# A change to a kernel

A Trainium2 kernel in Tile. Each change is traced through the code before it is run; then its result is given, and at the end why.

## The inputs

From the reference program:

~~~python
D_MODEL = 1024
BATCH = 1
SEQ = 2048
DEPTH = 1
DEC_BATCH = 8
DEC_SEQ = 1
PAST_LEN = 2048
PAGE_SIZE = 128
SSM_WIDTH = D_MODEL
SSM_GROUP = 16
SSM_GROUPS = SSM_WIDTH // SSM_GROUP
SSM_STATE = 64
SSM_CHUNK = 128
N_HEADS = 16
HEAD_DIM = D_MODEL // N_HEADS
N_KV_HEADS = 4
KV_GROUP = N_HEADS // N_KV_HEADS
ATTN_WIDTH = N_HEADS * HEAD_DIM
KV_WIDTH = N_KV_HEADS * HEAD_DIM
WINDOW = 128
ATTN_BLOCK = WINDOW
N_BUCKETS = 32
MAX_DISTANCE = WINDOW
NEG_INF = -1e30
LN_EPS = 1e-5
DEEPNORM_ALPHA = (2 * DEPTH) ** 0.25
DEEPNORM_BETA = (8 * DEPTH) ** -0.25
SPLITS = (SSM_WIDTH, SSM_WIDTH, ATTN_WIDTH, KV_WIDTH, KV_WIDTH, ATTN_WIDTH, D_MODEL, D_MODEL)
D_IN = SSM_WIDTH * 2 + ATTN_WIDTH * 2 + KV_WIDTH * 2 + D_MODEL * 2
kernel_name = "hybrid_s5_swa_gated_decoder_step"
~~~

The reference program's inputs, by name, type and shape:

~~~text
x_prompt: float32 [1, 2048, 1024]
x_sample: float32 [8, 1, 1024]
c_prompt: float32 [1, 1024]
c_sample: float32 [8, 1024]
state_ssm_re: float32 [1, 8, 64, 64]
state_ssm_im: float32 [1, 8, 64, 64]
cache_swa_k: float32 [1, 8, 128, 4, 64]
cache_swa_v: float32 [1, 8, 128, 4, 64]
w_ada: float32 [1, 1024, 3072]
b_ada: float32 [1, 3072]
w_in: float32 [1, 1024, 6656]
ssm_lambda_re: float32 [1, 64, 64]
ssm_lambda_im: float32 [1, 64, 64]
ssm_log_delta: float32 [1, 64]
ssm_b_re: float32 [1, 64, 64, 16]
ssm_b_im: float32 [1, 64, 64, 16]
ssm_c_re: float32 [1, 64, 16, 64]
ssm_c_im: float32 [1, 64, 16, 64]
ssm_d: float32 [1, 1024]
w_glu: float32 [1, 1024, 1024]
b_glu: float32 [1, 1024]
attn_sinks: float32 [1, 16]
rel_bias: float32 [32, 16]
w_branch_s: float32 [1, 1024, 1024]
w_branch_a: float32 [1, 1024, 1024]
w_out: float32 [1, 1024, 1024]
ln_g: float32 [1, 1024]
ln_b: float32 [1, 1024]
~~~

## The kernel

This version passes the check below. Parts that the changes do not touch are left out, as marked.

~~~python
import math
from contextlib import ExitStack
import numpy as np
import concourse.bass as bass
import concourse.tile as tile
from concourse import mybir
F32 = mybir.dt.float32
F32R = mybir.dt.float32r
I32 = mybir.dt.int32
AF = mybir.ActivationFunctionType
OP = mybir.AluOpType
AX = mybir.AxisListType
PSUM = bass.MemoryType.PSUM
DRAM = bass.MemoryType.DRAM
D = 1024
T = 2048
NS = 8
KT = 8
ORD = (0, 3, 1, 4, 2)
G = 64
# ... lines 21 to 31 left out
class Trunk:
    def __init__(self, tc, I, O):
        self.tc, self.nc, self.I, self.O = tc, tc.nc, I, O
    def pool(self, es, name, bufs=1, space=None):
        kw = {"space": space} if space is not None else {}
        return es.enter_context(self.tc.tile_pool(name=name, bufs=bufs, reuse_waits="tile", **kw))
    def split_w(self, parts, st=None):
# ... lines 39 to 43 left out
        hi = self.wp.tile([128, KT, 128], F32R, name="whi")
        lo = self.wp.tile([128, KT, 128], F32R, name="wlo")
        nc.scalar.copy(hi, st)
        nc.vector.tensor_tensor(lo, st, hi, op=OP.subtract)
# ... lines 48 to 52 left out
        ps = self.gp.tile([128, 512], F32, name="acc")
# ... lines 54 to 58 left out
    def chunk_k(self, ps, W, X, c, k):
        (hi, lo), (xh, xl), n = W, X[c], CH[c][1]
        for i, (w, x) in enumerate(((hi, xh), (hi, xl), (lo, xh))):
            self.nc.tensor.matmul(ps[:, :n], w[:, k, :], x[:, k, :], start=(k == 0 and i == 0), stop=(k == KT - 1 and i == 2))
    def products(self, jobs, X, nxt=None, tick=None, first=ORD):
        for i, (parts, evac, begin, end) in enumerate(jobs):
# ... lines 65 to 68 left out
            for ci, c in enumerate(ORD if i else first):
# ... lines 70 to 85 left out
    def phase_in(self):
        nc, I = self.nc, self.I
        es = self.es
        self.cp = self.pool(es, "const")
        self.wp = self.pool(es, "wts", 2)
        self.dp = self.pool(es, "scr", 1, DRAM)
        self.ev = self.pool(es, "ev", 2)
        self.xA = self.pool(es, "xA")
        self.tes = ExitStack()
        cp, dp = self.pool(self.tes, "constA"), self.dp
        self.ident = cp.tile([128, 128], F32, name="ident")
        self.cT = cp.tile([128, KT, 9], F32, name="cT")
        self.dT = cp.tile([16, G], F32, name="dT")
        self.qs = cp.tile([128, 8, NS], F32, name="qs")
        self.ks = cp.tile([128, 2, NS], F32, name="ks")
        self.zas = cp.tile([128, 8, NS], F32, name="zas")
# ... lines 102 to 106 left out
        self.vD = dp.tile([T + NS, 256], F32, name="vD")
        self.gateD = dp.tile([9, D], F32, name="gateD")
        self.biasD = dp.tile([16, 128 * 384], F32, name="biasD")
        for nm in ("zs", "gs", "ga", "ys", "pa", "m"):
            setattr(self, nm + "D", [dp.tile([128, T + NS], F32, name=f"{nm}D{i}") for i in range(8)])
        for nm in ("za", "oz"):
            setattr(self, nm + "P", [dp.tile([4, 128, T + NS], F32, name=f"{nm}P{i}") for i in range(2)])
            setattr(self, nm + "D", [getattr(self, nm + "P")[m // 4][m % 4] for m in range(8)])
# ... lines 115 to 120 left out
        with ExitStack() as pes:
            p = self.pool(pes, "p0")
            pp = self.pool(pes, "p0ps", 1, PSUM)
# ... lines 124 to 126 left out
            nc.sync.dma_start(self.ident, I["c_ident"])
# ... lines 128 to 130 left out
            pt = pp.tile([128, KT, 9], F32, name="tr", bufs=4)
            for k in range(KT):
                nc.tensor.transpose(pt[:, k, :], c9[:, k * 128:(k + 1) * 128], self.ident[:9, :9])
            nc.vector.tensor_copy(self.cT, pt)
            c32 = p.tile([128, KT, 32], F32, name="c32")
            nc.gpsimd.memset(c32, 0.0)
            nc.scalar.copy(c32[:, :, :9], pt)
            bn = p.tile([16, 128], F32, name="bn")
            nc.sync.dma_start(bn, I["b_ada"][0, :2 * D].rearrange("(k p) -> k p", p=128))
            pt = pp.tile([128, 16], F32, name="tr", bufs=4)
            nc.tensor.transpose(pt, bn, self.ident[:16, :16])
            bT = p.tile([128, 16], F32, name="bT")
            nc.vector.tensor_copy(bT, pt)
            b1 = p.tile([128, KT], F32, name="b1")
            nc.vector.tensor_scalar(b1, bT[:, KT:], 1.0, None, op0=OP.add)
            pm = pp.tile([128, 4, 128], F32, name="pm")
# ... lines 147 to 155 left out
            def ada(k):
                for q in range(KT):
                    for e in range(2):
                        n = 2 * e + q % 2
                        nc.tensor.matmul(pm[32 * n:32 * n + 32, k % 4], c32[:, q], was[k // 2][:, k % 2, e, q],
                                         start=(q < 2), stop=(q >= KT - 2), tile_position=(0, 32 * n))
                md = p.tile([128, 128], F32, name="md", bufs=2)
                nc.scalar.copy(md, pm[:, k % 4])
                pt = pp.tile([128, 4, 32], F32, name="tr", bufs=4)
                nc.tensor.transpose(pt, md, self.ident)
                for o, b, e in ((sh, bT, 0), (sc, b1, 1)):
                    nc.vector.tensor_copy(o[:, k], pt[:, 2 * e, :9])
                    nc.vector.scalar_tensor_tensor(o[:, k], pt[:, 2 * e + 1, :9], b[:, k:k + 1], o[:, k], op0=OP.add, op1=OP.add)
# ... lines 169 to 173 left out
            for ci, c in enumerate(ORD + (None,)):
                if c is not None:
                    o, n = CH[c]
                    xh = self.xA.tile([128, KT, n], F32R, name=f"hh{c}", tag=f"xh{n}", bufs=3 if n == 512 else 1)
                    xl = self.xA.tile([128, KT, n], F32R, name=f"hl{c}", tag=f"xl{n}", bufs=3 if n == 512 else 1)
# ... lines 179 to 198 left out
                for k in range(KT):
                    if c is not None:
                        while len(pts) <= min(k + (2 if ci == 0 else 0), KT - 1):
                            pt = pp.tile([128, 512], F32, name="tr", bufs=4)
                            for t in range(nt):
                                nc.tensor.transpose(pt[:, t * 128:(t + 1) * 128], xs[t][:, len(pts) * 128:(len(pts) + 1) * 128],
                                                    self.ident)
                            pts.append(pt)
                        pt = pts[k]
# ... lines 208 to 210 left out
                        nc.scalar.activation(xh[:, k, :m], pt[:, :m], AF.Identity, bias=sh[:, k, 0:1], scale=sc[:, k, 0:1])
                        if k in (2, 5):
                            nc.scalar.activation(h[:, :m], pt[:, :m], AF.Identity, bias=sh[:, k, 0:1], scale=sc[:, k, 0:1])
                        else:
                            nc.vector.tensor_scalar(h[:, :m], pt[:, :m], sc[:, k, 0:1], sh[:, k, 0:1], op0=OP.mult, op1=OP.add)
                        (nc.gpsimd if k in (0, 3, 6) else nc.vector).tensor_tensor(xl[:, k, :m], h[:, :m], xh[:, k, :m],
                                                                                  op=OP.subtract)
# ... lines 218 to 223 left out
                if ci == 1:
                    self.early = self.ev.tile([128, 512], F32, name="early", tag="ev")
                    nc.scalar.copy(self.early, acc1)
                if c == 4:
                    x = p.tile([8, D], F32, name="x", bufs=8)
                    nc.sync.dma_start(x, I["x_sample"].rearrange("b s d -> (b s) d"))
                    pt = pp.tile([128, KT, 8], F32, name="tr", bufs=4)
                    for k in range(KT):
                        nc.tensor.transpose(pt[:, k, :], x[:, k * 128:(k + 1) * 128], self.ident[:8, :8])
                    h = p.tile([128, KT, 8], F32, name="hs")
                    nc.vector.tensor_tensor(h, pt, sc[:, :, 1:9], op=OP.mult)
                    nc.vector.tensor_tensor(h, h, sh[:, :, 1:9], op=OP.add)
                    nc.vector.tensor_copy(xh[:, :, 256:264], h)
                    nc.vector.tensor_tensor(xl[:, :, 256:264], h, xh[:, :, 256:264], op=OP.subtract)
# ... lines 238 to 241 left out
    def _cmul(self, eng, o, a, b, t1, t2):
        (orr, oi), (ar, ai), (br, bi) = o, a, b
        tt = eng.tensor_tensor
        tt(t1, ar, br, op=OP.mult)
        tt(t2, ai, bi, op=OP.mult)
        tt(orr, t1, t2, op=OP.subtract)
        tt(t1, ar, bi, op=OP.mult)
        tt(t2, ai, br, op=OP.mult)
        tt(oi, t1, t2, op=OP.add)
    def _exp(self, p, out, x):
# ... lines 252 to 256 left out
        v.tensor_scalar(kf, xc, 1.4426950408889634, MG + 127.0, op0=OP.mult, op1=OP.add)
        ti = p.tile([128, G], I32, name="e_i")
        v.tensor_scalar(ti, kf.bitcast(I32), 23, None, op0=OP.logical_shift_left)
        v.tensor_scalar(kf, kf, MG + 127.0, None, op0=OP.subtract)
        r = p.tile([128, G], F32, name="e_r")
        v.scalar_tensor_tensor(r, kf, -0.693359375, xc, op0=OP.mult, op1=OP.add)
        v.scalar_tensor_tensor(r, kf, 2.12194440e-4, r, op0=OP.mult, op1=OP.add)
        co = [1.0 / math.factorial(i) for i in range(8)]
        v.tensor_scalar(xc, r, co[7], co[6], op0=OP.mult, op1=OP.add)
        for i in range(5, -1, -1):
            v.tensor_tensor(xc, xc, r, op=OP.mult)
            v.tensor_scalar(xc, xc, co[i], None, op0=OP.add)
        v.tensor_tensor(out, xc, ti.bitcast(F32), op=OP.mult)
    def ssm_prep(self):
        nc, tc, I = self.nc, self.tc, self.I
        v = nc.vector
        p, pq, pp = self.prp, self.prp, self.sps
# ... lines 274 to 287 left out
        pl = pp.tile([128, 2, G], F32, name="tr")
        for s in range(2):
            nc.tensor.transpose(pl[:, s, :], nat[:, s].rearrange("g s p -> g (s p)"), self.ident[:64, :64])
        lr, li = small("lr"), small("li")
        v.tensor_copy(lr, pl[:, 0])
        v.tensor_copy(li, pl[:, 1])
        yield
        self._exp(p, dt, dt)
        yield
# ... lines 297 to 299 left out
        yield
# ... lines 301 to 303 left out
        v.tensor_scalar(kf, th, 1.0 / (2 * math.pi), MG, op0=OP.mult, op1=OP.add)
        v.tensor_scalar(kf, kf, MG, None, op0=OP.subtract)
# ... lines 306 to 308 left out
        for cc in (c1, c2, c3):
            v.scalar_tensor_tensor(th, kf, -cc, th, op0=OP.mult, op1=OP.add)
        v.tensor_scalar(th, th, -math.pi, math.pi, op0=OP.max, op1=OP.min)
        sn, hf, cs = small("sn"), small("hf"), small("cs")
        nc.scalar.activation(sn, th, AF.Sin)
        nc.scalar.activation(hf, th, AF.Sin, scale=0.5)
        v.tensor_tensor(cs, hf, hf, op=OP.mult)
        v.tensor_scalar(cs, cs, -2.0, 1.0, op0=OP.mult, op1=OP.add)
        ar, ai = small("ar"), small("ai")
        v.tensor_tensor(ar, mag, cs, op=OP.mult)
        v.tensor_tensor(ai, mag, sn, op=OP.mult)
        yield
        t1, t2 = small("t1"), small("t2")
        nr, den = small("nr"), small("den")
        v.tensor_scalar(nr, ar, -1.0, None, op0=OP.add)
        v.tensor_tensor(den, lr, lr, op=OP.mult)
        v.tensor_tensor(t1, li, li, op=OP.mult)
        v.tensor_tensor(den, den, t1, op=OP.add)
        v.reciprocal(den, den)
        cr, ci = small("cr"), small("ci")
        v.tensor_tensor(t1, nr, lr, op=OP.mult)
        v.tensor_tensor(t2, ai, li, op=OP.mult)
        v.tensor_tensor(t1, t1, t2, op=OP.add)
        v.tensor_tensor(cr, t1, den, op=OP.mult)
        v.tensor_tensor(t1, ai, lr, op=OP.mult)
        v.tensor_tensor(t2, nr, li, op=OP.mult)
        v.tensor_tensor(t1, t1, t2, op=OP.subtract)
        v.tensor_tensor(ci, t1, den, op=OP.mult)
        crs, cis = signed("crs", cr, "dt"), signed("cis", ci, "lr")
        yield
# ... lines 339 to 342 left out
        e = (cs, sn)
        for i in range(3):
            n = (small(f"ec{i}", ("e_x", "hf", "nr")[i]), small(f"es{i}", ("e_r", "th", "den")[i]))
            self._cmul(v, n, e, e, t1, t2)
            e = n
        e8 = e
        for i in range(4):
            tg = (("e_x", "e_r"), ("hf", "th"), ("e_x", "e_r"), ("mag", "li"))[i]
            n = (small(f"fc{i}", tg[0]), small(f"fs{i}", tg[1]))
            self._cmul(v, n, e, e, t1, t2)
            e = n
        e128 = e
        yield
# ... lines 356 to 360 left out
        for k in range(2, 9):
            h = k // 2
            self._cmul(v, (pw[:, 0, k, :], pw[:, 1, k, :]), (pw[:, 0, h, :], pw[:, 1, h, :]),
                       (pw[:, 0, k - h, :], pw[:, 1, k - h, :]), t1, t2)
        yield
        hn = p.tile([64, NS, 2, 64], F32, name="hn", tag="pk", bufs=2)
        nc.sync.dma_start(hn[:, :, 0, :], I["state_ssm_re"][0].rearrange("b g p -> g b p"))
        nc.sync.dma_start(hn[:, :, 1, :], I["state_ssm_im"][0].rearrange("b g p -> g b p"))
        ph = pp.tile([128, NS, G], F32, name="tr")
        for b in range(NS):
            nc.tensor.transpose(ph[:, b, :], hn[:, b].rearrange("g s p -> g (s p)"), self.ident[:64, :64])
        hold = p.tile([128, G, NS], F32, name="hold")
        v.tensor_copy(hold, ph.rearrange("p b g -> p g b"))
        hs = p.tile([128, G, NS], F32, name="hs", tag="bn")
        v.tensor_scalar(hs[0:64], hold[64:128], -1.0, None, op0=OP.mult)
        v.tensor_copy(hs[64:128], hold[0:64])
        ah = p.tile([128, G, NS], F32, name="ah")
        v.tensor_tensor(ah, hold, ar[:, :, None].to_broadcast([128, G, NS]), op=OP.mult)
        v.tensor_tensor(hs, hs, ai[:, :, None].to_broadcast([128, G, NS]), op=OP.mult)
        v.tensor_tensor(ah, ah, hs, op=OP.add)
        yield
        dn = p.tile([64, 16], F32, name="dn")
        nc.sync.dma_start(dn, I["ssm_d"][0].rearrange("(g c) -> g c", c=16))
        pd = pp.tile([16, G], F32, name="tr")
        nc.tensor.transpose(pd, dn, self.ident[:64, :64])
# ... lines 386 to 389 left out
        yield
        def fetch(qd):
            gs = slice(qd * 16, qd * 16 + 16)
# ... lines 393 to 405 left out
        for qd in range(4):
            g0 = qd * 16
            gs = slice(g0, g0 + 16)
# ... lines 409 to 418 left out
            v.tensor_tensor(pk[:, :, oBB:oBB + 16], q1, q2, op=OP.add)
            v.tensor_tensor(q1, bn[:, 1], bc(crs), op=OP.mult)
            v.tensor_tensor(q2, bn[:, 0], bc(ci), op=OP.mult)
            v.tensor_tensor(pk[:, :, oBBs:oBBs + 16], q1, q2, op=OP.subtract)
            yield
            pc = pp.tile([128, 2, 2, 128], F32, name="tr")
            for s in range(2):
                for q in range(2):
                    nc.tensor.transpose(pc[:, s, q, :], cn[:, s, q, :], self.ident)
# ... lines 428 to 439 left out
            yield
            for oC, oS, e, first in ((oC1, oS1, e8, 1), (oC2, oS2, e128, 0)):
                if first:
# ... lines 443 to 449 left out
                lv = 1 if first else 2
                while lv < 16:
                    if first:
# ... lines 453 to 466 left out
                v.tensor_tensor(q1, q1, q2, op=OP.add)
                v.tensor_scalar(q1, q1, -0.5, 1.5, op0=OP.mult, op1=OP.add)
# ... lines 469 to 471 left out
                if not first:
                    v.tensor_scalar(pk[:, :, oN2:oN2 + 16], S, -1.0, None, op0=OP.mult)
                yield
            nc.sync.dma_start(self.packD[qd], pk)
            yield
    def u_job(self, up, m):
# ... lines 478 to 483 left out
        def evac(c, ps):
# ... lines 485 to 487 left out
            nc.scalar.copy(u[:, :, 8 + o // 8:8 + (o + n) // 8], ps[:, :n].rearrange("p (n j) -> p j n", j=8))
            if c == 4:
                nc.scalar.copy(u[:, 0, 0:8], ps[:, 256:264])
                nc.scalar.copy(u[:, 7, 264:272], ps[:, 256:264])
# ... lines 492 to 505 left out
    def kq_job(self, m):
        nc = self.nc
        def evac(c, ps):
            o, n = CH[c]
            z = self.ev.tile([128, 512], F32, name="kq", tag="ev")
            nc.scalar.copy(z[:, :n], ps[:, :n])
            n -= n % 256
            nc.scalar.dma_start((self.kD[m] if m < 2 else self.qD[(m - 2) // 4][(m - 2) % 4])[:, o:o + n], z[:, :n])
            if c == 4:
                nc.gpsimd.tensor_copy(self.ks[:, m, :] if m < 2 else self.qs[:, m - 2, :], z[:, 256:264])
            if c == 4 and m < 2:
                pt = self.sps.tile([128, 2, 128], F32, name="tr", bufs=1)
                nc.tensor.transpose(pt[:, 0], z[:, 128:256], self.ident)
                nc.tensor.transpose(pt[:8, 1], z[:, 256:264], self.ident)
                kn = self.ev.tile([128, 2, 128], F32, name="kn", tag="ev")
                nc.vector.tensor_copy(kn[:, 0], pt[:, 0])
                nc.vector.tensor_copy(kn[:8, 1], pt[:8, 1])
                ms = slice(m * 128, (m + 1) * 128)
                nc.sync.dma_start(self.O["pk"][0, 0].rearrange("w g d -> w (g d)")[:, ms], kn[:, 0])
                nc.sync.dma_start(self.O["sk"][0, :, 127].rearrange("b g d -> b (g d)")[:, ms], kn[:8, 1])
        w = self.I["w_in"][0]
        return (self.cols(w, K0 + m * 128) if m < 2 else self.cols(w, Q0 + (m - 2) * 128)), evac, None, None
    def raw_job(self, i):
        nc = self.nc
        c0, m, dst = self.rawq[i]
        def evac(c, ps):
            o, n = CH[c]
            z = self.ev.tile([128, 512], F32, name="zr", tag="ev")
            nc.scalar.copy(z[:, :n], ps[:, :n])
            nc.scalar.dma_start(dst[:, o:o + n], z[:, :n])
        return self.raw_parts(i), evac, None, None
    def raw_parts(self, i):
        c0, m, _ = self.rawq[i]
        return self.cols(self.I["w_in"][0], c0 + m * 128)
    def gate(self, p):
        nc, I = self.nc, self.I
# ... lines 542 to 548 left out
        for k in range(KT):
            w = p.tile([128, D], F32, name="wg")
            nc.sync.dma_start(w, wa[k * 128:(k + 1) * 128, 2 * D:])
            for n in range(4):
                nc.tensor.matmul(pg[32 * n:32 * n + 9], self.cT[:, k, :], w[:, n * 256:(n + 1) * 256],
                                 start=(k == 0), stop=(k == KT - 1), tile_position=(0, 32 * n))
            yield
        for n in range(4):
            r = slice(32 * n, 32 * n + 9)
            nc.vector.tensor_tensor(gr[r], gr[r], pg[r], op=OP.add)
            nc.sync.dma_start(self.gateD[:, n * 256:(n + 1) * 256], gr[r])
        yield
    def phase1(self, ues, up):
        nc, I = self.nc, self.I
        w = I["w_in"][0]
        with ExitStack() as ses:
            self.sps = self.pool(ses, "sp1", 2, PSUM)
            with ues, ExitStack() as es:
                self.prp = self.pool(es, "prep")
# ... lines 568 to 576 left out
                self.products(jobs, self.X, self.cols(w, ZA0), self.every(3, side), first=ORD[1:])
                for _ in side:
                    pass
            with ExitStack() as es:
                p = self.pool(es, "p1z", 2)
                side = self.gate(p)
                self.products([self.za_job(m) for m in range(2)], self.X, self.cols(w, ZA0 + 256), self.every(2, side))
                for _ in side:
                    pass
                self.v_proj(p)
        for nm, src in (("sk", "cache_swa_k"), ("sv", "cache_swa_v")):
            self.tc.keep_in_program_order(
                nc.sync.dma_start(self.O[nm][0, :, 0:127].rearrange("b w g d -> b w (g d)"),
                                  I[src][0, :, 1:128].rearrange("b w g d -> b w (g d)")))
    def v_proj(self, p):
        nc, I = self.nc, self.I
# ... lines 593 to 596 left out
        nc.scalar.copy(vh, st)
        nc.vector.tensor_tensor(vl, st, vh, op=OP.subtract)
        for c, (o, n) in enumerate(CH):
            xh, xl = self.X[c]
            for t in range((n + 127) // 128):
# ... lines 602 to 604 left out
                ts = slice(t * 128, t * 128 + mt)
                for k in range(KT):
                    for x, w in ((xh, vh), (xh, vl), (xl, vh)):
                        nc.tensor.matmul(ps[:mt, :256], x[:, k, ts], w[:, k, :], start=(i == 0), stop=(i == 23))
                        i += 1
                vt = self.ev.tile([128, 256], F32, name="vt", tag="ev")
                nc.scalar.copy(vt[:mt], ps[:mt, :256])
                if mt == 128:
                    nc.scalar.dma_start(self.vD[o + t * 128:o + t * 128 + 128], vt)
                else:
                    nc.scalar.dma_start(self.vD[T:T + NS], vt[:8])
                    nc.sync.dma_start(self.O["sv"][0, :, 127].rearrange("b g d -> b (g d)"), vt[:8])
        nc.sync.dma_start(self.O["pv"][0, 0].rearrange("w g d -> w (g d)"), self.vD[T - 128:T])
    @staticmethod
    def pipeline(units, stages, ii):
        n = len(units)
        for t in range(ii * (n - 1) + len(stages)):
            for u in range(n):
                s = t - ii * u
                if 0 <= s < len(stages):
                    stages[s](units[u])
            yield
    def ssm_pairs(self, p, pp, ii):
# ... lines 628 to 636 left out
        def load(s):
            pr = s["pr"]
            m, gl = divmod(2 * pr, 8)
            qd, gi = divmod(2 * pr, 16)
# ... lines 641 to 646 left out
        def b_mat(s):
# ... lines 648 to 654 left out
            v.tensor_tensor(bt, bt, b2, op=OP.add)
            rot_tables(s, 0)
        def rot_tables(s, g):
            pk = s["pk"]
            if g == 0:
                s["rot"] = p.tile([128, 2, 2, 256], F32, name="rot")
                s["cs"], s["sn"] = s["rot"][:, 0], s["rot"][:, 1]
# ... lines 662 to 665 left out
            def lo(o):
                return pk[:, g, None, None, o:o + 16].to_broadcast(B)
            ov = s["rot"][:, :, g].rearrange("p e (a b) -> p e a b", a=16)
            v.tensor_tensor(ov, up(oC2), lo(oC1), op=OP.mult)
            v.tensor_tensor(tm.rearrange("p e (a b) -> p e a b", a=16), up(oN2), lo(oS1), op=OP.mult)
            v.tensor_tensor(s["rot"][:, :, g], s["rot"][:, :, g], tm, op=OP.add)
        def c_mat(s):
            pk = s["pk"]
            ps = pp.tile([128, 2, 128], F32, name="tr", bufs=1)
            for g in range(2):
                nc.tensor.transpose(ps[:, g], s["bt"][:, g].rearrange("p c j -> p (c j)"), self.ident)
            s["bl"] = p.tile([128, 2, 128], F32, name="bl", bufs=1)
            nc.scalar.copy(s["bl"], ps)
# ... lines 679 to 684 left out
            v.tensor_tensor(ce, ce, c2, op=OP.add)
            rot_tables(s, 1)
        def t_mat(s):
            pr, pk, ce = s["pr"], s["pk"], s["ce"]
            ps = pp.tile([64, 128], F32, name="tr", bufs=1)
            dg = p.tile([64, 16], F32, name="dg", bufs=1)
            kt = p.tile([64, 128], F32, name="kt", tag="tm", bufs=1)
            for g in range(2):
                nc.tensor.matmul(ps[32 * g:32 * g + 32], pk[:, g, oBB:oBB + 32], ce[:, g, 0:8].rearrange("p k c -> p (k c)"),
                                 start=True, stop=True, tile_position=(0, 32 * g))
            for g in range(2):
                gq.tensor_tensor(dg[32 * g:32 * g + 16], self.ident[:16, :16],
                                 self.dT[:, 2 * pr + g:2 * pr + g + 1].to_broadcast([16, 16]), op=OP.mult)
            nc.scalar.copy(kt, ps)
            for g in range(2):
                r = slice(32 * g, 32 * g + 16)
                v.tensor_tensor(kt[r, 0:16], dg[r], ps[r, 0:16], op=OP.add)
            td = tD[pr % 2]
# ... lines 703 to 707 left out
        def x_in(s):
            pk, cs, sn = s["pk"], s["cs"], s["sn"]
            xp = pp.tile([128, 2, 512], F32, name="xp", bufs=1)
            for g in range(2):
                nc.tensor.matmul(xp[:, g, :264], s["bl"][:, g], s["u"][:, g, 8:272], start=True, stop=True)
            t1 = s["t1"] = p.tile([128, 2, 256], F32, name="t1", bufs=1)
# ... lines 714 to 716 left out
            v.tensor_tensor(t1, X, cs, op=OP.mult)
            v.tensor_tensor(t2[0:64], X[64:128], sn[64:128], op=OP.mult)
            v.tensor_tensor(t2[64:128], X[0:64], sn[0:64], op=OP.mult)
            pr = s["pr"]
            v.tensor_tensor(self.hnew[:, 2 * pr:2 * pr + 2], pk[:, :, oAH:oAH + 8], xp[:, :, 256:264], op=OP.add)
            v.tensor_tensor(t1, t1, t2, op=OP.add)
        def scan(s):
            pk, cs, sn, t1 = s["pk"], s["cs"], s["sn"], s["t1"]
            for g in range(2):
                v.tensor_tensor_scan(t1[:, g], pk[:, g, oR8:oR8 + 1].to_broadcast([128, 256]), t1[:, g], 0.0,
                                     op0=OP.mult, op1=OP.add)
# ... lines 728 to 731 left out
            v.tensor_tensor(t2[0:64], t1[64:128], sn[64:128], op=OP.mult)
            v.tensor_tensor(t2[64:128], t1[0:64], sn[0:64], op=OP.mult)
            v.tensor_tensor(t1, t1, cs, op=OP.mult)
            v.tensor_tensor(t2, t1, t2, op=OP.subtract)
            pr = s["pr"]
            gq.tensor_copy(self.sfin[:, 2 * pr:2 * pr + 2], S[:, :, 264])
        def y_out(s):
            m, gl = s["m"], s["gl"]
            yp = pp.tile([128, 2, 512], F32, name="yp", bufs=1)
# ... lines 741 to 748 left out
        def gap(s):
            pass
        stages = [load, gap, b_mat, c_mat, t_mat, x_in, gap, scan, gap, gap, gap, y_out]
        return self.pipeline([{"pr": i} for i in range(32)], stages, ii)
    def states_out(self, p, pp):
        nc, O = self.nc, self.O
        pt = pp.tile([64, 128], F32, name="tr", bufs=1)
        nc.tensor.transpose(pt, self.sfin, self.ident)
        st = p.tile([64, 128], F32, name="sfo", bufs=1)
        nc.vector.tensor_copy(st, pt)
        nc.sync.dma_start(O["pr"][0, 0], st[:, 0:64])
        nc.sync.dma_start(O["pi"][0, 0], st[:, 64:128])
        for h in range(2):
            pt = pp.tile([64, 4, 128], F32, name="tr", bufs=1)
            for b in range(4):
                nc.tensor.transpose(pt[:, b], self.hnew[:, :, h * 4 + b], self.ident)
            st = p.tile([64, 4, 128], F32, name="hno", bufs=1)
            nc.vector.tensor_copy(st, pt)
            nc.sync.dma_start(O["sr"][0, h * 4:h * 4 + 4].rearrange("b g p -> g b p"), st[:, :, 0:64])
            nc.sync.dma_start(O["si"][0, h * 4:h * 4 + 4].rearrange("b g p -> g b p"), st[:, :, 64:128])
    def phase2(self, n2, ii):
        self.rawq = [(ZS0, m, self.zsD[m]) for m in range(8)] + [(GS0, m, self.gsD[m]) for m in range(8)] + \
                    [(GA0, m, self.gaD[m]) for m in range(8)]
        with ExitStack() as es:
            pp = self.sps = self.pool(es, "sp2", 2, PSUM)
            p = self.pool(es, "p2", 2)
            self.hnew = p.tile([128, G, NS], F32, name="hnew", bufs=1)
            self.sfin = p.tile([128, G], F32, name="sfin", bufs=1)
            side = self.ssm_pairs(p, pp, ii)
            jobs = [self.za_job(m) for m in range(2, 8)] + [self.kq_job(m) for m in range(10)] + [self.raw_job(i) for i in range(n2)]
            self.products(jobs, self.X, self.raw_parts(n2), lambda: next(side, None))
            for _ in side:
                pass
            self.states_out(p, pp)
    def softmax(self, p, t1, mx, sk, nh, kw):
        nc = self.nc
        v = nc.vector
        v.tensor_reduce(mx, t1[:, :, kw], axis=AX.X, op=OP.max)
        v.tensor_tensor(mx, mx, sk, op=OP.max)
        nm = p.tile([128, nh], F32, name="nm")
        v.tensor_scalar(nm, mx, -1.0, None, op0=OP.mult)
        es = p.tile([128, nh], F32, name="es")
        v.tensor_tensor(es, sk, mx, op=OP.subtract)
        den = p.tile([128, nh], F32, name="den")
        for h in range(nh):
            nc.scalar.activation(t1[:, h, kw], t1[:, h, kw], AF.Exp, bias=nm[:, h:h + 1], accum_out=den[:, h:h + 1])
        nc.scalar.activation(es, es, AF.Exp)
        v.tensor_tensor(den, den, es, op=OP.add)
        v.reciprocal(den, den)
        for h in range(nh):
            v.tensor_scalar(t1[:, h, kw], t1[:, h, kw], den[:, h:h + 1], None, op0=OP.mult)
    def attn_setup(self, p, pp):
        nc, I = self.nc, self.I
        oh = p.tile([32, 129], F32, name="oh")
        nc.sync.dma_start(oh, I["c_onehot"])
        rb = p.tile([32, 16], F32, name="rb")
        nc.sync.dma_start(rb, I["rel_bias"])
        pr = pp.tile([16, 129], F32, name="pt", bufs=2)
# ... lines 807 to 813 stand in the diff
        pb = pp.tile([128, 129], F32, name="pt", bufs=2)
        nc.tensor.matmul(pb, rr.rearrange("b s h -> b (s h)"), oh, start=True, stop=True)
        t1 = p.tile([128, 1, 129], F32, name="t1s")
        nc.vector.tensor_copy(t1[:, 0], pb)
        yield
        kc = p.tile([128, NS, 256], F32, name="kc")
        vc = p.tile([128, NS, 256], F32, name="vc")
        nc.sync.dma_start(kc, I["cache_swa_k"][0].rearrange("b w g d -> w b (g d)"))
        nc.sync.dma_start(vc, I["cache_swa_v"][0].rearrange("b w g d -> w b (g d)"))
        vn = p.tile([1, NS, 256], F32, name="vn")
        nc.sync.dma_start(vn, self.vD[T:T + NS].rearrange("(o b) d -> o b d", o=1))
        sk = p.tile([128, 1], F32, name="sk")
        nc.sync.dma_start(sk, bass.AP(tensor=I["attn_sinks"].tensor, offset=I["attn_sinks"].offset,
                                      ap=[[0, NS], [1, 16], [1, 1]]))
        qm = p.tile([128, 2048], F32, name="qm")
        nc.gpsimd.memset(qm, 0.0)
        for m in range(8):
            P, g = m // 4, m % 4 // 2
            for s in range(2):
                o = P * 128 + 2 * m + s
                nc.gpsimd.tensor_copy(qm[g * 64:(g + 1) * 64, o:o + 7 * 272 + 1:272], self.qs[s * 64:(s + 1) * 64, m, :])
        yield
        ss = pp.tile([128, 129], F32, name="po", bufs=1)
        for b in range(NS):
            pk = pp.tile([128, 2, 128], F32, name="pt", bufs=2)
            for P in range(2):
                nc.tensor.transpose(pk[:, P], kc[:, b, P * 128:(P + 1) * 128], self.ident)
            kt = p.tile([128, 2, 129], F32, name="kts", bufs=2)
            nc.vector.tensor_copy(kt[:, :, 0:128], pk)
            nc.vector.tensor_copy(kt[:, :, 128], self.ks[:, :, b])
# ... lines 844 to 854 stand in the diff
        pT = p.tile([128, NS, 32], F32, name="pTs")
        pl = p.tile([1, NS, 32], F32, name="pls")
        nc.gpsimd.memset(pT, 0.0)
        nc.gpsimd.memset(pl, 0.0)
# ... lines 859 to 869 stand in the diff
        po = pp.tile([128, 2, 2, 128], F32, name="po", bufs=1)
        for i in range(2):
            for P in range(2):
                nc.tensor.transpose(po[:, i, P], so[:, i, P * 128:(P + 1) * 128], self.ident)
        yield
        oz = p.tile([128, 8, NS], F32, name="ozs")
        pv = po.rearrange("p i q (n h) -> p q h i n", n=4)
        for s in range(2):
            for P in range(2):
                for g in range(2):
                    hd = 8 * P + 4 * g + s
                    m = 4 * P + 2 * g
                    nc.scalar.copy(oz[s * 64:(s + 1) * 64, m:m + 2].rearrange("p a (i n) -> p a i n", i=2),
                                   pv[g * 64:(g + 1) * 64, P, hd:hd + 3:2])
        nc.vector.tensor_tensor(oz, oz, self.zas, op=OP.mult)
        for P in range(2):
            nc.scalar.dma_start(self.ozP[P][:, :, T:].rearrange("a p n -> p a n"), oz[:, 4 * P:4 * P + 4])
        yield
    def attn_blocks(self, p, pp, ii):
        nc, I = self.nc, self.I
        v = nc.vector
# ... lines 891 to 900 stand in the diff
        def load(s):
            P, blk = s["P"], s["blk"]
            ts = slice(128 * blk, 128 * blk + 128)
            if blk == 0:
                bias = cur["bias"] = p.tile([128, 8, 384], F32, name="bias", bufs=1)
                for i in range(4):
                    for e in range(2):
                        src = self.biasD[8 * P + 2 * i + e, 127:127 + 383 * 128].rearrange("(i l) -> i l", l=383)
                        nc.sync.dma_start(bias[:, 4 * e + i, 0:256], src[:, 0:256])
                        nc.sync.dma_start(bias[:, 4 * e + i, 256:384], src[:, 0:128])
            s["bias"] = cur["bias"]
            s["kw"] = slice(0, 256) if blk else slice(0, 128)
            s["hs"] = (0, 1) if blk else (0,)
            s["qf"] = p.tile([128, 4, 128], F32, name="qf", bufs=1)
            nc.sync.dma_start(s["qf"], self.qD[P][:, :, ts].rearrange("a p n -> p a n"))
# ... lines 916 to 926 stand in the diff
            q1 = p.tile([128, 4, 128], F32R, name="q1", bufs=1)
            nc.scalar.copy(q0[A], qf[A])
            v.tensor_tensor(q0[B], qf[A], q0[A], op=OP.subtract)
            nc.scalar.copy(q1[B], qf[B])
            v.tensor_tensor(q1[A], qf[B], q1[B], op=OP.subtract)
            s["q"] = (q0, q1)
# ... lines 933 to 987 stand in the diff
            pp = self.pool(es, "sp3", 2, PSUM)
            with ExitStack() as es2:
                p = self.pool(es2, "p3s")
                side = self.attn_setup(p, pp)
                self.products([self.raw_job(i) for i in range(n2, n2 + n3)], self.X, self.raw_parts(n2 + n3),
                              lambda: next(side, None))
                for _ in side:
                    pass
            with ExitStack() as es2:
                p = self.pool(es2, "p3", 2)
                side = self.attn_blocks(p, pp, ii)
                self.products([self.raw_job(i) for i in range(n2 + n3, 22)], self.X, self.raw_parts(22), lambda: next(side, None))
                for _ in side:
                    pass
    def turn(self, jobs, X, nxt, src, where):
        new = [None] * 5
        def load(c):
            new[c] = self.load_x(c, src, where[c])
        load(0)
        self.products(jobs[:1], X, jobs[1][0])
        parts, evac, begin, end = jobs[1]
        def last(c, ps):
            evac(c, ps)
            if c != 2:
                load({0: 1, 1: 2, 3: 3, 4: 4}[c])
        self.products([(parts, last, begin, end)], X, nxt)
        return new
    def load_x(self, c, src, where):
        nc = self.nc
        n = CH[c][1]
        pool = self.xA if where == "A" else self.xB
        b = 3 if where == "A" and n == 512 else 1
        hi = pool.tile([128, KT, n], F32R, name=f"xh{c}", tag=f"xh{n}", bufs=b)
        lo = pool.tile([128, KT, n], F32R, name=f"xl{c}", tag=f"xl{n}", bufs=b)
        parts = self.y_parts(n) if src == self.from_y else [(lambda a: a[:, :, :n],) * 2]
        for k in range(KT):
            if k % 2 == 0:
                if self.nxst == 1 and k % 4:
                    st = self.wp.tile([128, 2, 512], F32, name="xst", tag="wst", bufs=1)
                else:
                    st = self.st.tile([128, 2, 512], F32, name="xst", bufs=self.nxst)
            src(k, c, st[:, k % 2])
            if k % 2:
                for sv, xv in parts:
                    nc.scalar.copy(xv(hi[:, k - 1:k + 1]), sv(st))
                    nc.vector.tensor_tensor(xv(lo[:, k - 1:k + 1]), sv(st), xv(hi[:, k - 1:k + 1]), op=OP.subtract)
        return hi, lo
    def from_y(self, k, c, st):
        nc = self.nc
        o, n = CH[c]
        n -= n % 256
        nc.sync.dma_start(st[:, :n].rearrange("p (j n) -> p j n", j=8), self.yD[k][:, :, 8 + o // 8:8 + (o + n) // 8])
        if c == 4:
            nc.sync.dma_start(st[:, 256:264], self.yD[k][:, 0, 0:8])
    @staticmethod
    def y_parts(n):
        m = n - n % 256
        out = [(lambda a: a[:, :, :m].rearrange("p k (j n) -> p k n j", j=8),
# ... lines 1046 to 1059 left out
    def phase4(self):
        nc, I = self.nc, self.I
        v, gq = nc.vector, nc.gpsimd
        es = ExitStack()
        self.tes.close()
        self.xB = self.pool(self.es, "xB")
        self.st = self.pool(es, "st4", 2)
# ... lines 1067 to 1071 left out
        def glu(m):
            def evac(c, ps):
# ... lines 1074 to 1077 left out
                nc.scalar.activation(sg[:, :n], ps[:, :n], AF.Sigmoid, bias=bg[:, m:m + 1])
                nc.scalar.activation(zs[:, :n], z[:, :n], AF.Sigmoid)
                gq.tensor_tensor(zs[:, :n], zs[:, :n], z[:, :n], op=OP.mult)
                gq.tensor_tensor(z[:, :n], X[c][0][:, m], X[c][1][:, m], op=OP.add)
# ... lines 1082 to 1086 left out
        self.products(jobs[:6], X, jobs[6][0], first=(0, 3, 1, 2, 4))
# ... lines 1088 to 1100 left out
        def branch_s(m):
            def evac(c, ps):
# ... lines 1103 to 1108 left out
                gq.tensor_tensor(t[:, :n], t[:, :n], pa[:, :n], op=OP.add)
# ... lines 1110 to 1117 left out
        es.close()
        self.ges.close()
        self.phase5(Wo, X0)
    def w_out_half(self, h):
        nc = self.nc
        wo = self.I["w_out"][0]
        hi = self.xA.tile([128, KT, 512], F32R, name=f"woh{h}", tag="xh512", bufs=3)
        lo = self.xA.tile([128, KT, 512], F32R, name=f"wol{h}", tag="xl512", bufs=3)
        for q in range(4):
# ... lines 1127 to 1132 left out
            qs = slice(q * 128, (q + 1) * 128)
            nc.scalar.copy(hi[:, :, qs], st)
            nc.vector.tensor_tensor(lo[:, :, qs], st, hi[:, :, qs], op=OP.subtract)
        return hi, lo
    def phase5(self, Wo, X0):
        nc, I = self.nc, self.I
        v, gq = nc.vector, nc.gpsimd
        es = ExitStack()
        gp = self.pool(es, "gp5", 4, PSUM)
        p = self.st = self.pool(es, "st5", 2)
        self.nxst = 1
        def row(name, tag, src, n0=0, n=128):
# ... lines 1145 to 1160 left out
        for ci, c in enumerate(seq):
# ... lines 1162 to 1166 left out
            for t in range((n + 127) // 128):
# ... lines 1168 to 1180 left out
                if r0:
                    xs = self.ev.tile([128, KT, 64], F32R, name="xs", tag="ev")
                    for q in range(2):
                        nc.scalar.copy(xs[:, :, 32 * q:32 * q + 32], X[q][:, :, n - mt:n])
                for h in range(D // w):
                    i = 0
                    hs = slice(h * w, (h + 1) * w)
                    if r0:
                        ps = gp.tile([128, 512], F32, name="po")
# ... lines 1190 to 1195 left out
                        tb = self.ev.tile([32, 512], F32, name="tb", tag="ev")
                        nc.scalar.copy(tb, ps[32:64])
                        v.tensor_tensor(r[:32, hs], tb, ps[:32], op=OP.add)
                        v.tensor_tensor(r[:32, hs], r[:32, hs], gt[:32, hs], op=OP.mult)
                    else:
                        ps = gp.tile([128, 512], F32, name="po")
                        ts = slice(t * 128, t * 128 + mt)
                        ws = slice(h * w % 512, h * w % 512 + w)
                        for k in range(KT):
                            for a, b in ((0, 0), (0, 1), (1, 0)):
                                nc.tensor.matmul(ps[:, :w], X[a][:, k, ts], Wo[h * w // 512][b][:, k, ws], start=(i == 0), stop=(i == 23))
                                i += 1
                        v.tensor_tensor(r[:, hs], ps[:, :w], gt[:, hs], op=OP.mult)
                    v.scalar_tensor_tensor(r[:mt, hs], x[:mt, hs], ALPHA, r[:mt, hs], op0=OP.mult, op1=OP.add)
                    v.bn_stats(bs[:mt, h], r[:mt, hs])
# ... lines 1211 to 1213 left out
                v.tensor_scalar(rs[:mt], mv[:mt, 1:2], 1e-5, None, op0=OP.add)
                gq.tensor_tensor(rs[:mt], rs[:mt], mh[:mt], op=OP.pow)
                if last:
                    parts = [(slice(0, 384), v, v), (slice(768, D), gq, gq), (slice(384, 768), v, v)]
                else:
                    parts = [(slice(0, D), v, v if mt < 128 else gq)]
                for c_, e1, e2 in parts:
                    v.tensor_scalar(r[:mt, c_], r[:mt, c_], mv[:mt, 0:1], rs[:mt], op0=OP.subtract, op1=OP.mult)
                    e1.tensor_tensor(r[:mt, c_], r[:mt, c_], lg[:mt, c_], op=OP.mult)
                    e2.tensor_tensor(r[:mt, c_], r[:mt, c_], lb[:mt, c_], op=OP.add)
                    nc.sync.dma_start(ydst[:, c_], r[r0:mt, c_])
        es.close()
    def run(self):
        self.es = ExitStack()
        with self.es:
# ... lines 1229 to 1238 left out
_OUTS = [("y", (1, 2048, 1024)), ("ys", (8, 1, 1024)), ("pr", (1, 1, 64, 64)), ("pi", (1, 1, 64, 64)),
         ("pk", (1, 1, 128, 4, 64)), ("pv", (1, 1, 128, 4, 64)), ("sr", (1, 8, 64, 64)), ("si", (1, 8, 64, 64)),
         ("sk", (1, 8, 128, 4, 64)), ("sv", (1, 8, 128, 4, 64))]
# ... lines 1242 to 1245 left out
def kernel(**inputs):
# ... lines 1247 to 1251 left out
    arrays, I, O = {}, {}, {}
# ... lines 1253 to 1256 left out
        I[n] = nc.dram_tensor(f"in_{n}", a.shape, _mybir.dt.from_np(a.dtype), kind="ExternalInput").ap()
# ... lines 1258 to 1262 left out
    return tuple(r.results[0][f"out_{n}"] for n, _ in _OUTS)
~~~

## The check

Each version is built for the chip and then run in the instruction-level simulator with its race detector on. The run must end, and the outputs must be finite and agree with the reference within bounds. A version can fail by a data race, a semaphore race, a deadlock, NaN or inf, wrong values, a read of memory that it has not written, or a refusal by the build. The simulator fills memory that was never written with NaN and refuses most reads of bytes that still belong to an earlier tile. Tile gives a tile its slot at its first write; tiles of one tag take their slots in the order in which the code first writes them, while other ready work may be reordered; a deadlock over slots is found when the kernel is built.

## Change 1, to the kernel above

~~~diff
--- before.py
+++ after.py
@@ -807,7 +807,7 @@
         nc.tensor.matmul(pr, rb, oh, start=True, stop=True)
         fr = p.tile([16, 384], F32, name="fr")
         nc.vector.memset(fr, NEG)
-        nc.vector.tensor_copy(fr[:, 127:256], pr)
+        nc.vector.tensor_scalar(fr[:, 127:256], pr, 8.0, None, op0=OP.mult)
         nc.sync.dma_start(self.biasD.rearrange("h (r l) -> h r l", l=384), fr[:, None, :].to_broadcast([16, 128, 384]))
         rr = p.tile([32, NS, 16], F32, name="rr")
         nc.vector.tensor_copy(rr, rb[:, None, :].to_broadcast([32, NS, 16]))
@@ -844,11 +844,13 @@
             for P in range(2):
                 i = b * 2 + P
                 nc.tensor.matmul(ss, qm[:, i * 128:(i + 1) * 128], kt[:, P], start=(i == 0), stop=(i == 15))
-            yield
+            if b % 2:
+                yield
         nc.vector.scalar_tensor_tensor(t1[:, 0], ss, 0.125, t1[:, 0], op0=OP.mult, op1=OP.add)
         mx = p.tile([128, 1], F32, name="mxs")
         self.softmax(p, t1, mx, sk, 1, slice(0, 129))
-        yield
+        for _ in range(4):
+            yield
         pk = pp.tile([128, 2, 128], F32, name="pt", bufs=2)
         nc.tensor.transpose(pk[:, 0], t1[:, 0, 0:128], self.ident)
         nc.tensor.transpose(pk[0:1, 1], t1[:, 0, 128:129], self.ident)
@@ -859,11 +861,13 @@
         nc.vector.tensor_copy(pT[:, :, 0:16], pk[:, 0].rearrange("p (b h) -> p b h", b=NS))
         nc.vector.tensor_copy(pl[:, :, 0:16], pk[0:1, 1].rearrange("p (b h) -> p b h", b=NS))
         po = pp.tile([128, 2, 256], F32, name="po", bufs=1)
-        for b in range(NS):
-            i, n = divmod(b, 4)
-            r = slice(32 * n, 32 * n + 32)
-            nc.tensor.matmul(po[r, i], pT[:, b], vc[:, b], start=True, stop=False, tile_position=(0, 32 * n))
-            nc.tensor.matmul(po[r, i], pl[:, b], vn[:, b], start=False, stop=True, tile_position=(0, 32 * n))
+        yield
+        for i in range(2):
+            for pm, vm, first in ((pT, vc, True), (pl, vn, False)):
+                for n in range(4):
+                    b = 4 * i + n
+                    nc.tensor.matmul(po[32 * n:32 * n + 32, i], pm[:, b], vm[:, b], start=first, stop=not first,
+                                     tile_position=(0, 32 * n))
         so = p.tile([128, 2, 256], F32, name="so")
         nc.vector.tensor_copy(so, po)
         yield
@@ -891,10 +895,10 @@
         A, B = slice(0, 64), slice(64, 128)
         sn = p.tile([128, 16], F32, name="skn", bufs=1)
         nc.sync.dma_start(sn, bass.AP(tensor=I["attn_sinks"].tensor, offset=I["attn_sinks"].offset, ap=[[0, 128], [1, 16]]))
-        sk = p.tile([128, 16], F32, name="skb", bufs=1)
+        nsk = p.tile([128, 16], F32, name="skb", bufs=1)
         for P in range(2):
-            v.tensor_copy(sk[:, 8 * P:8 * P + 8].rearrange("p (s i) -> p s i", s=2),
-                          sn[:, 8 * P:8 * P + 8].rearrange("p (i s) -> p s i", s=2))
+            v.tensor_scalar(nsk[:, 8 * P:8 * P + 8].rearrange("p (s i) -> p s i", s=2),
+                            sn[:, 8 * P:8 * P + 8].rearrange("p (i s) -> p s i", s=2), -1.0, None, op0=OP.mult)
         kh = p.tile([128, 2, 256], F32R, name="kh", bufs=1)
         kl = p.tile([128, 2, 256], F32R, name="kl", bufs=1)
         cur = {}
@@ -916,11 +920,8 @@
             s["kf"] = p.tile([128, 2, 128], F32, name="kf", bufs=1)
             for h in range(2):
                 nc.sync.dma_start(s["kf"][h * 64:(h + 1) * 64], self.kD[P][:, ts].rearrange("(g d) n -> d g n", g=2))
-            vf = p.tile([128, 128], F32, name="vf", bufs=3)
-            nc.sync.dma_start(vf, self.vD[ts, P * 128:(P + 1) * 128])
-            old = cur.get("v")
-            s["v"] = (vf, old) if blk % 2 == 0 else (old, vf)
-            cur["v"] = vf
+            s["vf"] = p.tile([128, 2, 64], F32, name="vf", bufs=1)
+            nc.sync.dma_start(s["vf"], self.vD[ts, P * 128:(P + 1) * 128].rearrange("t (g d) -> t g d", g=2))
         def conv(s):
             qf, kf = s["qf"], s["kf"]
             q0 = p.tile([128, 4, 128], F32R, name="q0", bufs=1)
@@ -933,55 +934,85 @@
             h = slice(128 * (s["blk"] % 2), 128 * (s["blk"] % 2) + 128)
             nc.scalar.copy(kh[:, :, h], kf)
             v.tensor_tensor(kl[:, :, h], kf, kh[:, :, h], op=OP.subtract)
+            vs = p.tile([128, 2, 128], F32R, name="vs", bufs=3)
+            nc.scalar.copy(vs[:, :, 0:64], s["vf"])
+            v.tensor_tensor(vs[:, :, 64:128], s["vf"], vs[:, :, 0:64], op=OP.subtract)
+            old = cur.get("v")
+            s["v"] = (vs, old) if s["blk"] % 2 == 0 else (old, vs)
+            cur["v"] = vs
         def scores(s, e):
             kw, qs = s["kw"], s["q"][e]
             b0 = 0 if s["blk"] % 2 else 128
-            t1 = s["t", e] = p.tile([128, 4, 256], F32, name="t1", bufs=3)
+            t1 = s["t", e] = p.tile([128, 4, 256], F32, name="t1", bufs=2)
+            if e == 0:
+                s["nm"] = p.tile([128, 8], F32, name="nm")
             for g in range(2):
                 ps = pp.tile([128, 2, 256], F32, name="ps", bufs=2)
                 for a2 in range(2):
                     for i, kk in enumerate((kh, kl)):
                         nc.tensor.matmul(ps[:, a2, kw], qs[:, 2 * g + a2], kk[:, g, kw], start=(i == 0), stop=(i == 1))
-                hd = slice(4 * e + 2 * g, 4 * e + 2 * g + 2)
-                v.scalar_tensor_tensor(t1[:, 2 * g:2 * g + 2, kw], ps[:, :, kw], 0.125, s["bias"][:, hd, b0:b0 + kw.stop],
-                                       op0=OP.mult, op1=OP.add)
-        def soft(s, e):
-            mx = p.tile([128, 4], F32, name="mx")
-            g4 = 4 * (2 * s["P"] + e)
-            self.softmax(p, s["t", e], mx, sk[:, g4:g4 + 4], 4, s["kw"])
-        def trans(s, e):
+                for a2 in range(2):
+                    h = 4 * e + 2 * g + a2
+                    hs = 8 * s["P"] + h
+                    v.tensor_tensor_reduce(t1[:, 2 * g + a2, kw], ps[:, a2, kw], s["bias"][:, h, b0:b0 + kw.stop], -0.125,
+                                           nsk[:, hs:hs + 1], OP.add, OP.min, s["nm"][:, h:h + 1])
+        def soft(s):
+            kw, nm = s["kw"], s["nm"]
+            es = p.tile([128, 8], F32, name="es")
+            v.tensor_tensor(es, nm, nsk[:, 8 * s["P"]:8 * s["P"] + 8], op=OP.subtract)
+            den = p.tile([128, 8], F32, name="den")
+            nc.scalar.activation(es, es, AF.Exp)
+            for h in range(8):
+                t1 = s["t", h // 4][:, h % 4, kw]
+                nc.scalar.activation(t1, t1, AF.Exp, bias=nm[:, h:h + 1], scale=-1.0, accum_out=den[:, h:h + 1])
+            v.tensor_tensor(den, den, es, op=OP.add)
+            v.reciprocal(den, den)
+            for h in range(8):
+                t1 = s["t", h // 4][:, h % 4, kw]
+                v.tensor_scalar(t1, t1, den[:, h:h + 1], None, op0=OP.mult)
+        def trans(s, g):
             for h in s["hs"]:
                 pt = pp.tile([128, 4, 128], F32, name="pt", bufs=2)
                 for a in range(4):
-                    nc.tensor.transpose(pt[:, a], s["t", e][:, a, h * 128:(h + 1) * 128], self.ident)
-                s["pT", e, h] = p.tile([128, 4, 128], F32, name="pT", bufs=4)
-                nc.scalar.copy(s["pT", e, h], pt)
-        def pv(s):
-            s["po"] = pp.tile([128, 4, 128], F32, name="po", bufs=1)
-            s["z4"] = p.tile([128, 4, 128], F32, name="z4")
-            nc.sync.dma_start(s["z4"], self.zaP[s["P"]][:, :, s["blk"] * 128:(s["blk"] + 1) * 128].rearrange("a p n -> p a n"))
+                    nc.tensor.transpose(pt[:, a], s["t", a // 2][:, 2 * g + a % 2, h * 128:(h + 1) * 128], self.ident)
+                hi, lo = s["pT", h] = [p.tile([128, 4, 128], F32R, name=f"p{w}{h}", bufs=1) for w in "hl"]
+                nc.scalar.copy(hi, pt)
+                v.tensor_tensor(lo, pt, hi, op=OP.subtract)
+        def pv(s, g):
+            if g == 0:
+                s["z4"] = p.tile([128, 4, 128], F32, name="z4")
+                nc.sync.dma_start(s["z4"], self.zaP[s["P"]][:, :, s["blk"] * 128:(s["blk"] + 1) * 128].rearrange("a p n -> p a n"))
+                s["o4"] = p.tile([128, 4, 128], F32, name="o4")
+            po = pp.tile([128, 2, 2, 128], F32, name="po", bufs=1)
             hs = s["hs"]
-            for g in range(2):
-                a = slice(2 * g, 2 * g + 2)
-                for h in hs:
-                    for e in range(2):
-                        nc.tensor.matmul(s["po"][e * 64:(e + 1) * 64, a], s["v"][h][:, g * 64:(g + 1) * 64], s["pT", e, h][:, a],
-                                         start=(h == hs[0]), stop=(h == hs[-1]))
+            pr = po.rearrange("p e a q -> p (e a q)")
+            ops = []
+            for h in hs:
+                hi, lo = (x.rearrange("p a q -> p (a q)") for x in s["pT", h])
+                w = s["v"][h][:, g]
+                ks = [slice(0, 128)] if len(hs) == 2 else [slice(0, 64), slice(64, 128)]
+                hi = [(pr, w[k], hi[k]) for k in ks]
+                lo = [(pr[0:64], w[:, 0:64], lo)]
+                ops += hi[:1] + lo + hi[1:] if h == hs[0] else lo + hi
+            for i, (o, w, x) in enumerate(ops):
+                nc.tensor.matmul(o, w, x, start=(i == 0), stop=(i == len(ops) - 1))
+            tb = p.tile([64, 2, 2, 128], F32, name="tb", bufs=1)
+            nc.scalar.copy(tb, po[64:128])
+            for e in range(2):
+                v.tensor_tensor(s["o4"][64 * e:64 * e + 64, 2 * g:2 * g + 2], tb[:, e], po[0:64, e], op=OP.add)
         def out(s):
             P, blk = s["P"], s["blk"]
             ts = slice(blk * 128, (blk + 1) * 128)
-            o4 = p.tile([128, 4, 128], F32, name="o4")
-            nc.scalar.copy(o4, s["po"])
+            o4 = s["o4"]
             nc.gpsimd.tensor_tensor(o4, o4, s["z4"], op=OP.mult)
             nc.sync.dma_start(self.ozP[P][:, :, ts].rearrange("a p n -> p a n"), o4)
-        def s3(s):
-            scores(s, 1)
-            soft(s, 0)
-        def s7(s):
-            pv(s)
+        def s9(s):
+            pv(s, 1)
             out(s)
-        stages = [load, conv, lambda s: scores(s, 0), s3, lambda s: soft(s, 1), lambda s: trans(s, 0),
-                  lambda s: trans(s, 1), s7]
+        def gap(s):
+            pass
+        stages = [load, conv, lambda s: scores(s, 0), lambda s: scores(s, 1), soft, gap, lambda s: trans(s, 0),
+                  lambda s: pv(s, 0), lambda s: trans(s, 1), s9]
         return self.pipeline([{"P": P, "blk": b} for P in range(2) for b in range(16)], stages, ii)
     def phase3(self, n2, n3, ii):
         with ExitStack() as es:
~~~

### Trace

1. The diff, hunk by hunk.
- Hunk 1: `fr[:, 127:256]` becomes `8*pr`; this feeds `biasD`.
- Hunk 2: fewer yields in the `ss` loop, four yields after `softmax`.
- Hunk 3: the sample `po` matmuls are reordered (PSUM tag `po`, [128,2,256] fp32, one bank): four starts, then four accumulations, per `i`.
- Hunk 4: `sk` becomes `nsk`, the negated sinks.
- Hunk 5: `vf` becomes [128,2,64], `bufs=1`.
- Hunk 6: new `vs` (F32R, `bufs=3`); `t1` goes from 3 to 2 slots; new `nm` and `tensor_tensor_reduce`; one `soft` for 8 heads; `trans` per `g` with tags `ph0, pl0, ph1, pl1` (`bufs=1`); new `pv` with `tb`, `o4`; 10 stages.

2. Arithmetic of the scores. Does `t1` still give the same softmax? If `tensor_tensor_reduce` computes `(ps + bias) * -0.125` with a min reduction seeded by `nsk`, then `t1 = -(0.125*ps + b)`, because `biasD` holds `8b`, and `nm = -max(score, sink)`. Then `Exp(-t1 + nm) = exp(score - max)` and `es = exp(nm - nsk) = exp(sink - max)`, which agree with `softmax`. The Trainium skill does not say what this instruction's arguments mean. Masked entries hold `NEG` unscaled; times -0.125 they are a large positive number, and `Exp` gives 0. The sample path takes its bias from `rr` and `pb`, not `fr`, so the factor 8 does not reach it. `nm[:, h]` is written for h 0..3 at `e=0` and 4..7 at `e=1`, both before `soft`.

3. Sample `po`. Does a later start wipe an open group? Each matmul writes `po[32*n:32*n+32, i]`, one quadrant per `n`. The Trainium skill, "PSUM — Partial Sum Buffer", states that a first matmul clears bits only on the quadrants it writes. For `i=0`, four starts on quadrants 0..3 are followed by four adds. For `i=1` the starts clear the bits again but keep the finished columns 0..255. All 128 partitions × 512 columns are written before `tensor_copy(so, po)`. The values are those of the old order.

4. Head mapping. `trans(s, g)` takes `a=0..3` from `s["t", a//2][:, 2g + a%2]`, so `pt` is ordered (e, a2). This matches `po` as `p e a q`. The result goes to `o4[64e:64e+64, 2g:2g+2]`, the layout of the old `s["po"][e*64:..., a]`. Both `g` fill all of `o4` before `out`.

5. `vs` and the key halves. At `blk=0`, `s["v"] = (vs, old)` with `hs=(0,)`, so `old` is unused. At `blk=1`, `(old, vs)`; at `blk=2`, `(vs, old)`. Half 0 is always the even block, as in `kh[:, :, h]`. `vs` of unit u is last read in `pv(u+1, 1)` at tick `ii*(u+1)+9`, and its slot is retaken in `conv(u+3)` at `ii*(u+3)+1`. At equal ticks the older unit is issued first, so `ii >= 4` is needed. `t1` with 2 slots: `scores(u+1, 0)` at `ii*(u+1)+2` needs the slot last read by `trans(u, 1)` at `ii*u+8`, so `ii >= 6`. The value of `ii` is in lines left out.

6. Slots of `ph/pl`. `trans(s,0)` at stage 6 writes them, `pv(s,0)` at stage 7 reads them, `trans(s,1)` at stage 8 takes the slots anew, `pv(s,1)` reads at stage 9. With `ii >= 6` the next unit's stage 6 comes after. No cycle appears here.

7. `pv` with two halves (`blk >= 1`). `ks = [slice(0,128)]`. For h=0: `(pr, w, hi)` with start, then `(pr[0:64], w[:, 0:64], lo)`. For h=1: `lo`, then `hi` with stop. The start covers 128 partitions × 512 columns, one bank. Rows 0..63 hold vh·ph + vh·pl, rows 64..127 hold vl·ph, and `tb + po[0:64]` sums them. All four matmuls have K=128, a single row tile. The add has one PSUM input and one SBUF input. This case is sound.

8. `pv` at `blk == 0` (the first unit, and unit 16). `ks = [slice(0,64), slice(64,128)]`, and `ops = hi[:1] + lo + hi[1:]`:
- op 0: `pr`, `w[0:64]`, `hi[0:64]`, K=64, operands at partition 0, start;
- op 1: `pr[0:64]`, `w[:, 0:64]`, `lo`, K=128;
- op 2: `pr`, `w[64:128]`, `hi[64:128]`, K=64, operands at partition 64, stop.
The sum is right: the two K halves add to the full product, and op 0 sets the bits on all four quadrants.

9. Are these writes kept apart in the bank? The Trainium skill, "TensorE: Matmul & The Clock Gate", states that the row tile follows the operands' start partition and that matmuls in distinct row groups run concurrently. So op 0 is row tile 0 and op 2 is row tile 64, both of size 64×128, both writing all quadrants of the one bank of `po`. The Trainium skill, "PSUM — Partial Sum Buffer", warns that two TensorE writes from different row tiles of one tiling mode into one bank × quadrant collide, and that software has to synchronise them. Tile gives two TensorE instructions queue order only. No printed line puts a semaphore between op 0 and op 2.

10. Does op 1 close it? Op 1 uses rows 0..127, so it shares rows with op 0 and with op 2, and it has a different tile size (128 rows, not 64). It cannot occupy the array beside op 0, and op 2 cannot load rows 64..127 beside op 1. The order `hi[:1] + lo + hi[1:]` places it exactly between the two half-row writes, so these are never neighbours on the queue. Across groups, `po` has `bufs=1` and the next start waits for the reads by `tb` and the adds. Whether an intervening full-row matmul counts as sufficient separation is not stated anywhere in the Trainium skill; by the row occupancy it separates them.

11. Remaining places. ScalarE reads `po[64:128]` while VectorE reads `po[0:64]`: different quadrants, and the add depends on `tb`. In `trans`, `lo` depends on `hi`, so the two reads of `pt` are ordered. PSUM tags keep their bank counts: `ps` 2, `pt` 2, `po` 1. SBUF per partition, old: `t1` 12288, `pT` 8192, `vf` 1536, total 22016. New: `t1` 8192, `ph/pl` 8192, `vf` 512, `vs` 3072, `tb` 2048, total 22016. No growth beyond a few small tiles.

12. Weighing. No fault is certain on the printed lines. The open points, by when they are met: `ii` below 6 would deadlock at build over `t1`; float32r matmuls with 64 output columns or K=64 could be refused; the row-tile writes of step 9 could be flagged as a bank conflict. The riskiest new access is op 2 into `pr` at `blk == 0`, closed by `ops += hi[:1] + lo + hi[1:]`. The forecast is a pass.

Verdict before the run: it passes the check (chance of passing: 62 in 100).

### Result

The version failed with a data race.

~~~text
PsumBankConflict: PSUM bank conflict (core 0): PE WRITE(po_9484) and the earlier PE WRITE(po_9484) both use PSUM bank 5, partitions 0-31, and nothing orders them: the earlier instruction is PE instruction #5012 and engine PE is only synchronized with PE instructions through #5004. PSUM collision: two Tensor Engine matmuls from different row tiles (stationary operands at SBUF partitions 0 and 64, tiling mode 64x128) write the same PSUM bank quadrant (partitions 0-127 and 0-127) without ordering. The PE array runs different row tiles of one tiling mode concurrently; on trn2 this is NRT error 1004 (PSUM_COLLISION) at 4 or more fp32 columns per matmul and silently wrong sums at 1-2 columns.
Prior Instruction I-9485 :  PE Matmult wait:S[Activation_49]>=415 out=[dt.float32@po_9484_set:[[512, 128], [1, 512]]] in=[dt.float32r@ph0_9468_set:[[512, 64], [1, 512]], dt.float32r@vs_9354_set:[[256, 64], [1, 128]]] start_tensor_calc=True stop_tensor_calc=False tile_size=(64, 128) tile_position=(0, 0) 
Current Instruction I-9487 :  PE Matmult out=[dt.float32@po_9484_set:[[512, 128], [1, 512]]] in=[dt.float32r@ph0_9468_set+32768:[[512, 64], [1, 512]], dt.float32r@vs_9354_set+16384:[[256, 64], [1, 128]]] start_tensor_calc=False stop_tensor_calc=True tile_size=(64, 128) tile_position=(64, 0)  update:S[PE_49]+=2
~~~

## Trying a fix

The message names two PE writes of `po_9484` in bank 5, I-9485 and I-9487, both in tiling mode 64x128, with stationary operands at partitions 0 and 64. At `blk == 0`, `ks` cuts `w` and `hi` into `slice(0, 64)` and `slice(64, 128)`, and `hi[:1] + lo + hi[1:]` issues both onto `pr`. The `lo` matmul between them, on which step 10 relied, gives no synchronization: PE is synchronized only through #5004, before the earlier write, #5012. The `ks` line set this off. A repair has to keep every write of the group in one row tile, while first and last still cover all of `pr`. Uncut `hi` alone would leave `lo` last on 64 partitions, so `lo` takes all of `w` too; this adds only the vl·pl term of the same product. The other printed matmuls of change 1 start their operands at partition 0.

~~~diff
--- before.py
+++ after.py
@@ -991,8 +991,5 @@
                 hi, lo = (x.rearrange("p a q -> p (a q)") for x in s["pT", h])
                 w = s["v"][h][:, g]
-                ks = [slice(0, 128)] if len(hs) == 2 else [slice(0, 64), slice(64, 128)]
-                hi = [(pr, w[k], hi[k]) for k in ks]
-                lo = [(pr[0:64], w[:, 0:64], lo)]
-                ops += hi[:1] + lo + hi[1:] if h == hs[0] else lo + hi
+                ops += [(pr, w, hi), (pr, w, lo)]
             for i, (o, w, x) in enumerate(ops):
                 nc.tensor.matmul(o, w, x, start=(i == 0), stop=(i == len(ops) - 1))
~~~

Every matmul of `pv` now has K=128 and writes 128 partitions × 512 columns, so a single row tile is used and queue order suffices. Start and stop cover the whole of `po`, and `tb + po[0:64]` gives (vh + vl)·(ph + pl). No slot or byte is added. The remaining risk is a fault that the early stop hid: a wrong value from `tensor_tensor_reduce`, or a race in the later units. A pass is likely. Chance of passing: 86 in 100.

The patched version passed the check.

The run confirms that the conflict is gone and the values hold; the patched version was not run on a chip. The patch cures the fault and gives up the K=64 split and the 64-column `lo` product, also at `blk >= 1`. "A repair has to keep every write of the group in one row tile" is too strong: a real wait or separate PSUM tiles would also do. That the last write must "cover all of `pr`" is untested.

## Why change 1 failed

The deciding rule is in the message and in the PSUM warning cited in step 9: writes from different row tiles of one tiling mode into one bank quadrant need explicit ordering, and queue position does not supply it. Before the change, `pv` multiplied all 128 rows of `s["v"][h]` and split only the output partitions by `e`, so it had no second row tile.

On trn2 overlapping row-tile writes give error 1004 at this width. Whether the full-row matmul in between keeps these two apart on a chip is not run.

The trace in hindsight. Steps 8 and 9 found the pair, quoted the rule, and noted "No printed line puts a semaphore between op 0 and op 2." Step 10 then closed it with "by the row occupancy it separates them", which takes an intervening matmul for a barrier. Its claim that "op 2 cannot load rows 64..127 beside op 1" is also unsupported: the TensorE page cited in step 9 lets a weight load into the background buffer run ahead of matmuls in flight. The cited warning asks software to synchronise, and `ops += hi[:1] + lo + hi[1:]` only sets issue order. Step 12 was therefore wrong to name that line as closing the access. The open finding of step 9 called for a forecast of a bank conflict.

The other doubts of step 12 did not arise. The build accepted the K=64 float32r matmuls and found no deadlock over `t1`, whose lines the patched version leaves alone. The 22016-byte totals recount correctly, and so do the tick counts behind the bounds on `ii` (4 and 6). Those bounds only ensure that the last reader is issued before the slot is retaken. Steps 5 and 12 did not show that a smaller `ii` deadlocks, since Tile may reorder other ready work.

To carry over. When a change slices a matmul's operands so that the pieces become different row tiles of one tiling mode (here 64x128, starting at partitions 0 and 64) and they write one PSUM bank quadrant, look for a real wait between them or for separate PSUM tiles, or keep the pieces in one row tile. Another matmul issued between them is not a wait, and edge trips such as `blk == 0` need their own trace.
